# A change to a kernel

A Trainium2 kernel in Tile. Each change is traced through the code before it is run; then its result is given, and at the end why.

## The inputs

From the reference program:

~~~python
D_MODEL = 1024
BATCH = 1
SEQ = 2048
DEPTH = 1
D_MIX = D_MODEL
CONV_CH = D_MIX // 2
CONV_WIDTH = 31
FOX_HEADS = 8
FOX_HEAD_DIM = 64
FOX_WIDTH = FOX_HEADS * FOX_HEAD_DIM
Q_BLOCK = 128
N_MEM = 256
MEM_HEADS = 4
MEM_HEAD_DIM = 128
MEM_INNER = MEM_HEADS * MEM_HEAD_DIM
D_FF = 4 * D_MODEL
EPS = 1e-6
NEG_INF = -1e30
IN_COLS = 2 * CONV_CH + 3 * FOX_WIDTH + FOX_HEADS
kernel_name = "hymba_conformer_fox_sandwich_memory"
_drawn_inputs = setup_inputs
def setup_inputs(seed: int = 0) -> dict:
    key = jax.random.key(seed)
    ks = jax.random.split(key, 24)
    nrm = lambda k, shape, fan_in: jax.random.normal(k, shape, jnp.float32) * (fan_in ** -0.5)
    gain = lambda k, shape: 1.0 + 0.05 * jax.random.normal(k, shape, jnp.float32)
    small = lambda k, shape: 0.02 * jax.random.normal(k, shape, jnp.float32)
    L = DEPTH
    return {
        "x": jax.random.normal(ks[0], (BATCH, SEQ, D_MODEL), jnp.float32),
        "mem": jax.random.normal(ks[1], (BATCH, N_MEM, D_MODEL), jnp.float32),
        "norm_mix_pre": gain(ks[2], (L, D_MODEL)),
        "norm_mix_post": gain(ks[3], (L, D_MODEL)),
        "w_in": nrm(ks[4], (L, D_MODEL, IN_COLS), D_MODEL),
        "b_forget": jax.random.uniform(ks[5], (L, FOX_HEADS), jnp.float32, 1.0, 5.0),
        "conv_w": nrm(ks[6], (L, CONV_WIDTH, CONV_CH), CONV_WIDTH),
        "conv_b": small(ks[7], (L, CONV_CH)),
        "conv_ln_g": gain(ks[8], (L, CONV_CH)),
        "conv_ln_b": small(ks[9], (L, CONV_CH)),
        "w_out": nrm(ks[10], (L, D_MIX, D_MODEL), D_MIX),
        "norm_mem_pre": gain(ks[11], (L, D_MODEL)),
        "norm_mem_post": gain(ks[12], (L, D_MODEL)),
        "norm_memkv": gain(ks[13], (L, D_MODEL)),
        "w_mq": nrm(ks[14], (L, D_MODEL, MEM_INNER), D_MODEL),
        "w_mk": nrm(ks[15], (L, D_MODEL, MEM_INNER), D_MODEL),
        "w_mv": nrm(ks[16], (L, D_MODEL, MEM_INNER), D_MODEL),
        "w_mo": nrm(ks[17], (L, MEM_INNER, D_MODEL), MEM_INNER),
        "norm_mlp_pre": gain(ks[18], (L, D_MODEL)),
        "norm_mlp_post": gain(ks[19], (L, D_MODEL)),
        "w_up": nrm(ks[20], (L, D_MODEL, D_FF), D_MODEL),
        "w_down": nrm(ks[21], (L, D_FF, D_MODEL), D_FF),
    }
def setup_inputs(seed=0):
    import zlib
    import numpy as np
    out = dict(_drawn_inputs(seed))
    spreads = {}
    factors = {'conv_ln_b': 4.148}
    for name, (base, spread) in spreads.items():
        noise = np.random.default_rng([zlib.crc32(name.encode()), seed]).standard_normal(out[name].shape)
        drawn = base * np.exp(spread * noise) if base else spread * noise
        out[name] = __import__('jax').numpy.asarray(drawn.astype(out[name].dtype))
    for name, factor in factors.items():
        out[name] = (out[name] * factor).astype(out[name].dtype)
    return out
~~~

## The kernel

This version passes the check below. Parts that the changes do not touch are left out, as marked.

~~~python
from contextlib import ExitStack, contextmanager
import numpy as np
import concourse.bass as bass
import concourse.tile as tile
from concourse import mybir
from concourse._compat import with_exitstack
from concourse.masks import make_identity
F32 = mybir.dt.float32
F32R = mybir.dt.float32r
AF = mybir.ActivationFunctionType
ALU = mybir.AluOpType
AX = mybir.AxisListType
PSUM = bass.MemoryType.PSUM
DRAM = bass.MemoryType.DRAM
P = 128
S = 2048
D = 1024
KT = D // P
TC = 512
NCH = S // TC
HALF = 1024
NH = 8
DH = 64
CONV = 31
PAD = CONV - 1
CCH = 512
NMEM = 256
MH = 4
DFF = 4096
EPS = 1e-6
NEG = -1e30
# ... lines 32 to 46 stand in the diff
    pinned = False
    def __init__(self, tc, engine):
        self.tc, self.engine = tc, engine
    def __getattr__(self, name):
        op = getattr(self.engine, name)
        def issue(*args, **kw):
            ins = op(*args, **kw)
# ... lines 54 to 57 left out
class Trunk:
    def __init__(self, ctx, tc, ins, out):
# ... lines 60 to 67 left out
        self.sb = pool("sb")
        self.pp = pool("ps", space=PSUM)
        self.dr = pool("dr", space=DRAM)
    def _t(self, pool, shape, dt, tag, bufs, name):
        self.n += 1
        return pool.tile(shape, dt, name=f"{name}_{self.n}", tag=tag, bufs=bufs)
    def tile(self, tag, shape, dt=F32, name="t"):
        return self._t(self.sb, shape, dt, tag, BUFS[tag], name)
    def ps(self, tag, shape=(P, TC)):
        return self._t(self.pp, list(shape), F32, tag, BUFS[tag], tag)
    def st(self, shape, dt=F32, name="st"):
        return self._t(self.sb, shape, dt, "st", 12, name)
    def dram(self, shape, dt=F32, name="d"):
        self.n += 1
        return self.dr.tile(shape, dt, name=f"{name}_{self.n}", tag=f"{name}_{self.n}")
# ... lines 83 to 88 left out
    def load(self, dst, src):
        self.nc.gpsimd.dma_start(dst, src)
    def store(self, dst, src):
        self.nc.sync.dma_start(dst, src)
    def add(self, out, a, b):
        self.v.tensor_tensor(out=out, in0=a, in1=b, op=ALU.add)
    def mul(self, out, a, b):
        self.v.tensor_tensor(out=out, in0=a, in1=b, op=ALU.mult)
    def split(self, hi, lo, x):
        self.a.copy(hi, x)
        self.v.tensor_tensor(out=lo, in0=x, in1=hi.bitcast(F32), op=ALU.subtract)
    def scaled_split(self, hi, lo, x, s):
        self.a.activation(hi, x, AF.Copy, scale=s)
        self.v.scalar_tensor_tensor(
            out=lo, in0=x, scalar=s, in1=hi.bitcast(F32), op0=ALU.mult, op1=ALU.subtract)
    def weight(self, src, shape, into=None, g=MAIN):
        with self.ahead(SCHED["hw"]):
            raw = self.tile("wr", [P] + shape, F32, "wr")
            self.nc.sync.dma_start(raw, src)
            if into is None:
# ... lines 109 to 111 left out
            self.split(hi, lo, raw)
        return hi, lo
    def wtiles(self, src, g=MAIN):
        wh, wl = self.weight(src, [KT, P], g=g)
        return [(wh[:, k], wl[:, k]) for k in range(KT)]
    def mm3(self, ps, lhs, rhs, first=True, last=True):
        mm = self.nc.tensor.matmul
        n = len(lhs)
        for j, ((ah, al), (bh, bl)) in enumerate(zip(lhs, rhs)):
# ... lines 121 to 123 left out
    def square_sum(self, ss, x, first, tag):
# ... lines 125 to 129 left out
        self.add(ss, ss, sq)
    def token_mean(self, ss, mean):
        n = ss.shape[1] // P
        ps = self.ps("stat")
# ... lines 134 to 136 left out
    def token_rstd(self, ss, mean):
        n = ss.shape[1] // P
        r = self.st([P, 4], name="rstd")[:, :n]
        self.a.activation(r, self.token_mean(ss, mean), AF.Sqrt, bias=self.eps, scale=1.0)
        self.v.reciprocal(r, r)
        return r
    def spread(self, r):
        n = r.shape[1]
        ps = self.ps("stat")
        for t in range(n):
            self.nc.tensor.matmul(ps[:, t * P : (t + 1) * P], r[:, t : t + 1].to_broadcast([P, P]), self.ident,
                                  start=True, stop=True)
        return ps[:, : n * P]
    @staticmethod
    def ktiles(hl):
        his, los = hl
        return [(his[k // 4][:, k % 4], los[k // 4][:, k % 4]) for k in range(KT)]
    def pair8(self, w, name, tags):
        ts = [self.tile(tag, [P, 4, w], F32R, name) for tag in tags]
        return ts[0::2], ts[1::2]
# ... lines 157 to 164 stand in the diff
        self.v.memset(self.mean_d, 1.0 / D)
        self.v.memset(self.mean_c, 1.0 / CCH)
        self.eps = ct([P, 1], "eps")
        self.v.memset(self.eps, EPS)
        self.a.activation(self.st([P, 1], name="warm"), self.eps, AF.Sqrt)
        self.g = ct([P, 7, KT], "gains")
        self.cw = ct([P, 4, CONV], "convw")
        self.cvec = ct([P, 3, 4], "cvec")
# ... lines 173 to 183 stand in the diff
        self.d_k = [[self.dram([2, 2, DH, HALF], name="dk") for _ in range(2)] for _ in range(4)]
        self.d_q = [[self.dram([2, 2, DH + 2, TC], name="dq") for _ in range(NCH)] for _ in range(4)]
# ... lines 186 to 191 stand in the diff
        self.d_x1 = [self.dram([P, KT, TC], name="dx1") for _ in range(NCH)]
        self.d_x2 = [self.dram([P, KT, TC], name="dx2") for _ in range(NCH)]
    def setup_late(self):
        nc, i = self.nc, self.i
        self.load(self.cw, i["conv_w"])
        self.load(self.cvec, i["cvec"])
        self.load(self.bf, i["b_forget"])
        z = self.tile("vs", [P, PAD], name="zpad")
        self.v.memset(z, 0.0)
        for t in range(4):
            self.store(self.d_u[t][:, :PAD], z)
        one = self.tile("mu", [NH, 2 * TC], name="one")
        self.v.memset(one, 1.0)
        for h in range(2):
            self.load(self.d_kx[h][:, 2], one[:, :HALF])
        for t in range(4):
            for c in range(NCH):
                self.load(self.d_q[t][c][:, :, DH:].rearrange("e l o t -> (e l) o t"),
                          one[:4].rearrange("p (o t) -> p o t", o=2))
        self.v.memset(self.wf.bitcast(F32), 0.0)
        raw = self.tile("vs", [P, KT, NH], name="wfraw")
        self.load(raw, i["w_f"])
        yield 1
        self.a.copy(self.wf[:, :, 0:NH], raw)
        self.v.tensor_tensor(out=self.wf[:, :, 32 : 32 + NH], in0=raw,
                                in1=self.wf[:, :, 0:NH].bitcast(F32), op=ALU.subtract)
    def mem_load(self):
        m = self.tile("bk", [P, KT, NMEM], name="mem")
        self.load(m, self.i["mem"].rearrange("k p t -> p k t"))
        return m[:, :4], m[:, 4:]
    def x_load(self, c, dma, tag, parts=2):
        xs = [self.tile(tag, [P, 4, TC], name="x") for _ in range(2)]
        n = KT // parts
        for k in range(0, KT, n):
            dma(xs[k // 4][:, k % 4 : k % 4 + n],
                self.i["x"][k : k + n, :, c * TC : (c + 1) * TC].rearrange("k p t -> p k t"))
        return xs
    def normed(self, xs, g, w, stag, out=None, tags=None):
        ss = self.tile(stag, [P, w], name="nss")
        for k in range(KT):
            self.square_sum(ss, xs[k // 4][:, k % 4], k == 0, stag)
# ... lines 233 to 237 left out
        sp = self.halves(out, xs, w, tags) if tags else iter(())
        for k in range(KT):
            x = xs[k // 4][:, k % 4]
            self.v.scalar_tensor_tensor(out=x, in0=x, scalar=g[:, k : k + 1], in1=r,
                                        op0=ALU.mult, op1=ALU.mult)
            if k % 2:
                if k > 1:
                    next(sp, None)
                yield 1.2
        for _ in sp:
            pass
    def halves(self, out, xs, w, tags):
        hl = self.pair8(w, "h", tags)
        out.extend(self.ktiles(hl))
        for k in range(0, KT, 2):
            sl = slice(k % 4, k % 4 + 2)
            self.split(hl[0][k // 4][:, sl], hl[1][k // 4][:, sl], xs[k // 4][:, sl])
            yield 1.2
    def memory(self):
# ... lines 257 to 259 left out
        yield from self.normed(m, self.g[:, 3], NMEM, "bs", mt, ["bu", "bp"] * 2)
        mk = self.tile("bk", [P, MH, 2, NMEM], F32R, name="mk")
        for h in range(MH):
            w = self.wtiles(i["w_mk"][h], SIDE)
            ps = self.ps("pt")
            self.mm3(ps[:, :NMEM], w, mt)
            self.split(mk[:, h, 0], mk[:, h, 1], ps[:, :NMEM])
            yield 2.6
        self.store(self.d_mk, mk.bitcast(F32))
        mv = self.tile("bk", [P, 2, 2, MH * P], F32R, name="mv")
        pss = [self.ps("sc") for _ in range(2)]
        for q in range(4):
            wh, wl = self.weight(i["w_mv"][q], [2, MH * P], g=SIDE)
            for t in range(2):
                sl = slice(t * P, (t + 1) * P)
# ... lines 275 to 281 left out
    def mix_in(self, h, ht, late, after):
# ... lines 283 to 298 left out
        for b in range(2):
            wv = []
            for q in range(2):
                wv.append([self.tile("mu", [P, 4, 256], F32R, name="wv") for _ in range(2)])
                self.weight(i["w_v"][b, q], [4, 256], wv[q])
            wk = [(wv[k // 4][0][:, k % 4], wv[k // 4][1][:, k % 4]) for k in range(KT)]
            for t in range(8):
                sl = slice((t % 4) * P, (t % 4 + 1) * P)
                ps = self.ps("mm")
                self.mm3(ps[:, :256], [(a[:, sl], bb[:, sl]) for a, bb in ht[t // 4]], wk)
                v = self.tile("ms", [P, 4, 2, DH], F32R, name="v")
                pv = ps[:, :256].rearrange("p (h d) -> p h d", d=DH)
# ... lines 311 to 327 left out
            sig = self.tile("ms", [P, TC], name="sig")
# ... lines 329 to 345 left out
            o = self.tile("mu", [P, 2, TC], F32R, name="qk")
# ... lines 347 to 352 left out
    def conv_push(self, c, t):
        box = {}
        def tap(w):
            cw = self.cw[:, t, w : w + 1]
            if w == 0:
                box["u"] = u = self.tile("vs", [P, PAD + TC], name="cu")
                self.load(u, self.d_u[t][:, c * TC : (c + 1) * TC + PAD])
                box["a"] = a = self.tile("vs", [P, TC], name="acc")
                self.v.tensor_scalar(out=a, in0=u[:, :TC], scalar1=cw, scalar2=self.cvec[:, 0, t : t + 1],
                                     op0=ALU.mult, op1=ALU.add)
            else:
                a = box["a"]
                ins = self.v.scalar_tensor_tensor(out=a, in0=box["u"][:, w : w + TC], scalar=cw, in1=a,
                                                  op0=ALU.mult, op1=ALU.add)
                self.tc.keep_in_program_order(ins)
            if w == CONV - 1:
                self.store(self.d_cu[c][:, t], a)
        for w in range(CONV):
            self.bg.append((c, 0.66, lambda w=w: tap(w)))
    def conv_norm(self, a, tag):
        tot = self.tile(tag, [P, TC], name="tot")
        self.add(tot, a[:, 0], a[:, 1])
        self.add(tot, tot, a[:, 2])
        self.add(tot, tot, a[:, 3])
        yield SCHED["y4"]
        mu = self.ps("stat")
        self.nc.tensor.matmul(mu, self.ones[:, 0:1].to_broadcast([P, P]), tot, start=True, stop=True)
        ss = self.tile(tag, [P, TC], name="lss")
        for t in range(4):
            self.v.scalar_tensor_tensor(out=a[:, t], in0=mu, scalar=-1.0 / CCH, in1=a[:, t],
                                        op0=ALU.mult, op1=ALU.add)
# ... lines 384 to 388 left out
        for t in range(4):
            self.mul(a[:, t], a[:, t], r)
            self.a.activation(a[:, t], a[:, t], AF.Silu, bias=self.cvec[:, 2, t : t + 1],
                              scale=self.cvec[:, 1, t : t + 1])
            yield SCHED["y4"]
    def gate(self, h, ht):
        nc = self.nc
        W = HALF
        z, e, u, ln = [self.tile("mu", [NH, W], name="gate") for _ in range(4)]
        for j in range(2):
            ps = self.ps("mm")
            for k in range(KT):
                xh, xl = ht[j][k]
                nc.tensor.matmul(ps[: 32 + NH], self.wf[:, k], xh, start=k == 0, stop=False)
                nc.tensor.matmul(ps[: 32 + NH], self.wf[:, k], xl, start=False, stop=k == KT - 1)
            sl = slice(j * TC, (j + 1) * TC)
            self.a.copy(e[:, sl], ps[32 : 32 + NH])
            self.v.scalar_tensor_tensor(
                out=z[:, sl], in0=ps[:NH], scalar=self.bf, in1=e[:, sl], op0=ALU.add, op1=ALU.add)
            yield 3.5
        self.a.activation(e, z, AF.Abs)
        self.a.activation(e, e, AF.Exp, scale=-1.0)
        self.v.tensor_scalar(out=u, in0=e, scalar1=1.0, scalar2=None, op0=ALU.add)
        self.v.scalar_tensor_tensor(out=e, in0=u, scalar=-1.0, in1=e, op0=ALU.add, op1=ALU.subtract)
        self.a.activation(ln, u, AF.Ln)
        self.v.reciprocal(u, u)
        self.mul(e, e, u)
        self.v.tensor_tensor(out=ln, in0=ln, in1=e, op=ALU.subtract)
        self.v.tensor_scalar(out=z, in0=z, scalar1=0.0, scalar2=None, op0=ALU.min)
        self.v.tensor_tensor(out=ln, in0=ln, in1=z, op=ALU.subtract)
        self.v.tensor_tensor_scan(
            out=u, data0=self.ones[:NH, 0:1].to_broadcast([NH, W]), data1=ln,
            initial=0.0 if h == 0 else self.carry, op0=ALU.mult, op1=ALU.add)
        if h == 0:
            self.a.copy(self.carry, u[:, W - 1 : W])
        self.split(e.bitcast(F32R), z.bitcast(F32R), u)
        self.store(self.d_kx[h][:, 0], e)
        self.store(self.d_kx[h][:, 1], z)
    def attend(self, c):
        nc = self.nc
        peaks, sums = [], []
        for hd in range(NH):
            T = {}
# ... lines 432 to 457 stand in the diff
            yield g, w, slice(g * HALF, g * HALF + w)
    def peaks(self, c, hd, T):
        nc = self.nc
        t, e = hd // 2, hd % 2
        L = TC * (c + 1)
        T["kb"] = kb = self.tile("bk", [P, L], F32R, name="kb")
        for g, w, sl in self.halves_of(L):
            self.load(kb[:DH, sl], self.d_k[t][g][e, 0, :, :w])
            self.load(kb[DH : DH + 3, sl], self.d_kx[g][hd, :, :w])
        q1 = self.tile("bq", [P, TC], F32R, name="q1")
        self.load(q1[: DH + 2], self.d_q[t][c][e, 0])
        mx = self.st([P, 4, 4], name="mx")
        for t4 in range(4):
            Lt = c * TC + (t4 + 1) * P
            for n, k0 in enumerate(range(0, Lt, TC)):
                w = min(TC, Lt - k0)
                ps = self.ps("sc")
                nc.tensor.matmul(ps[:, :w], q1[: DH + 2, t4 * P : (t4 + 1) * P], kb[: DH + 2, k0 : k0 + w],
                                 start=True, stop=True)
                if k0 + w == Lt:
                    self.v.tensor_tensor_reduce(
                        out=ps[:, :w], in0=ps[:, :w], in1=self.mask[:, TC - w :], op0=ALU.add, op1=ALU.max,
                        scale=1.0, scalar=-3e38, accum_out=mx[:, t4, n : n + 1])
                else:
                    self.v.tensor_reduce(mx[:, t4, n : n + 1], ps, axis=AX.X, op=ALU.max)
                yield 0.23 * w / TC
            if t4 == 1:
                T["ka"] = ka = self.tile("bk", [P, L], F32R, name="ka")
                T["v"] = v = self.tile("bk", [P, L // P, P], F32R, name="vv")
                T["q"] = q = self.tile("bu", [P, 2, TC], F32R, name="q")
                for g, w, sl in self.halves_of(L):
                    self.load(ka[:, sl], self.d_k[t][g][e, :, :, :w].rearrange("l d t -> (l d) t"))
                    self.load(v[:, 8 * g : 8 * g + w // P], self.d_v[g][hd, :, : w // P])
                for r in range(2):
                    self.load(q[r * DH : (r + 1) * DH, 0], self.d_q[t][c][e, 0, :DH])
                self.load(q[: DH + 2, 1], self.d_q[t][c][e, 1])
        nm = self.st([P, 4], name="nm")
        self.v.tensor_reduce(nm, mx[:, :, : c + 1], axis=AX.X, op=ALU.max, negate=True)
        ps = self.ps("stat")
        nc.tensor.transpose(ps[:4, :P], nm, self.ident)
        mr = self.tile("row", [4, P], F32R, name="mr")
        self.a.copy(mr, ps[:4, :P])
        self.store(self.d_m[c][hd], mr.bitcast(F32))
        self.load(T["q"][DH + 2 : DH + 3, 1], self.d_m[c][hd].rearrange("a b -> (a b)")[None])
    def values(self, c, hd, T):
        nc = self.nc
        e = hd % 2
# ... lines 505 to 550 stand in the diff
    def residual(self, ys, ss, xs, dst):
        r = self.token_rstd(ss, self.mean_d)
        yield 1.5
        r = self.spread(r)
        yield 1
        for k in range(KT):
            y = ys[k // 2][:, k % 2]
            self.mul(y, y, r)
            self.add(y, y, xs[k // 4][:, k % 4])
# ... lines 560 to 577 stand in the diff
                          self.d_rs[c].rearrange("(t e) n -> e t n", e=2)[e : e + 1, 2 * b : 2 * b + 2]
                          .to_broadcast([DH, 2, TC]))
        yield 1
# ... lines 581 to 593 stand in the diff
            ps = self.ps(g["ps"])
            self.mm3(ps, w, kt)
            self.take_y(ps, ys, f, self.g[:, 1], ss, g["s"])
            yield 5.2
        xs = self.x_load(c, self.load, g["k"])
        yield from self.residual(ys, ss, xs, self.d_x1[c])
        h2 = self.pair8(TC, "h2", [g["k"]] * 4)
        s2 = self.tile(g["s"], [P, TC], name="s2s")
        for k in range(KT):
            x = ys[k // 2][:, k % 2]
            self.scaled_split(h2[0][k // 4][:, k % 4], h2[1][k // 4][:, k % 4], x, self.g[:, 2, k : k + 1])
            self.square_sum(s2, x, k == 0, g["s"])
            yield SCHED["y2"]
        sc = self.token_rstd(s2, self.mean_d)
        self.v.tensor_scalar(out=sc, in0=sc, scalar1=float(P) ** -0.5, scalar2=None, op0=ALU.mult)
        yield from self.cross(c, h2, sc, g)
# ... lines 610 to 622 stand in the diff
            self.split(*q2[f], ps)
            yield 5.2
        mk = self.tile(g["k"], [P, MH, 2, NMEM], F32R, name="mk2")
        self.load(mk, self.d_mk)
        mv = self.tile(g["k"], [P, 2, 2, MH * P], F32R, name="mv2")
        self.load(mv, self.d_mv)
        o2 = [self.tile(g["k"], [P, 2, 2, TC], F32R, name="mo") for _ in range(2)]
        os = []
        pend = None
        for hd in range(MH + 1):
            if hd < MH:
                qh, ql = q2[hd]
                p = self.tile(g["u"], [P, 4, NMEM], name="mp")
                rsum = self.st([P, 4], name="rsum")
                for a in range(2):
                    ps = self.ps(g["ps"])
                    for b in range(2):
                        qsl = slice((2 * a + b) * P, (2 * a + b + 1) * P)
                        self.mm3(ps[:, b * NMEM : (b + 1) * NMEM], [(qh[:, qsl], ql[:, qsl])],
                                 [(mk[:, hd, 0], mk[:, hd, 1])])
                    mx = self.st([P, 2], name="mmx")
                    self.v.tensor_reduce(mx, ps.rearrange("p (b m) -> p b m", b=2), axis=AX.X, op=ALU.max)
                    self.v.scalar_tensor_tensor(out=mx, in0=mx, scalar=-1.0, in1=sc[:, 2 * a : 2 * a + 2],
                                                   op0=ALU.mult, op1=ALU.mult)
                    for b in range(2):
                        t = 2 * a + b
                        self.a.activation(p[:, t], ps[:, b * NMEM : (b + 1) * NMEM], AF.Exp,
                                             bias=mx[:, b : b + 1], scale=sc[:, t : t + 1],
                                             accum_out=rsum[:, t : t + 1])
                    yield 0.7
                self.v.reciprocal(rsum, rsum)
# ... lines 654 to 657 left out
            if pend is not None:
                pp, ph = pend
                pts = []
                for m in range(2):
                    ps = self.ps(g["tp"])
                    for t in range(4):
                        nc.tensor.transpose(ps[:, t * P : (t + 1) * P], pp[:, t, m * P : (m + 1) * P], self.ident)
                    pt = self.tile(g["u2"], [P, 2, TC], F32R, name="mpt")
                    self.split(pt[:, 0], pt[:, 1], ps)
                    pts.append((pt[:, 0], pt[:, 1]))
                    yield 0.6
                ps = self.ps(g["pv"])
                dsl = slice(ph * P, (ph + 1) * P)
                self.mm3(ps, [(mv[:, m, 0, dsl], mv[:, m, 1, dsl]) for m in range(2)], pts)
                o = o2[ph // 2][:, ph % 2]
                self.split(o[:, 0], o[:, 1], ps)
                os.append((o[:, 0], o[:, 1]))
# ... lines 675 to 681 stand in the diff
            self.load(xs[b], self.d_x1[c][:, 4 * b : 4 * b + 4])
        for f2 in range(4):
            wh, wl = self.weight(i["w_mo"][f2], [2, MH, P], g=g)
            for e in range(2):
                f = 2 * f2 + e
                ps = self.ps(g["ps"])
                self.mm3(ps, [(wh[:, e, k], wl[:, e, k]) for k in range(MH)], os)
# ... lines 689 to 702 stand in the diff
        r4 = self.tile("row", [P, 4], name="r2")
# ... lines 704 to 710 stand in the diff
        ht, r4 = self.h3.pop(c)
        ys = [self.tile("mk", [P, 4, TC], name="yacc") for _ in range(2)]
        ssy = r2 = None
        def up(f):
            hid = self.tile("mu", [P, 2, TC], F32R, name="hid")
            w = self.wtiles(i["w_up"][f])
            ps = self.ps("mm")
            self.mm3(ps, w, ht)
            r = self.tile("ms", [P, TC], name="relu")
            self.a.activation(r, ps, AF.Relu)
            self.a.activation(r, r, AF.Square)
            self.split(hid[:, 0], hid[:, 1], r)
# ... lines 723 to 725 left out
        for f in range(5):
            hids.append(up(f))
            next(before, None)
            next(before, None)
            yield 5.2
        for _ in before:
            pass
        for blk in range(nb):
            cur, hids = hids[:4], hids[4:]
            if blk == nb - 1 and c == NCH - 1:
                yield from self.finale(c, cur, ys, r4)
                return
            if blk == nb - 1:
                r2 = self.tile("ms", [P, TC], name="r2b")
                self.a.copy(r2, self.spread(r4))
                ssy = self.tile("ms", [P, TC], name="ssy")
            for o2 in range(4):
                wh, wl = self.weight(i["w_down"][blk, o2], [2, 4, P])
                for e in range(2):
                    o = 2 * o2 + e
                    ps = self.ps("mm")
                    self.mm3(ps, [(wh[:, e, k], wl[:, e, k]) for k in range(4)], cur)
                    y = ys[o // 4][:, o % 4]
                    if blk == 0:
                        self.a.copy(y, ps)
                    else:
                        self.add(y, ps, y)
                    if blk == nb - 1:
                        self.mul(y, y, r2)
                        self.square_sum(ssy, y, o == 0, "ms")
                if blk == nb - 1:
                    for _ in range(3):
                        next(ahead, None)
                yield 5.2
            for f in range(4 * blk + 5, min(4 * blk + 9, DFF // P)):
                hids.append(up(f))
                yield 5.2
        for _ in ahead:
            pass
        self.fin[c] = (ys, ssy)
    def finale(self, c, cur, ys, r4):
        ws = []
        for o2 in range(4):
            w = self.tile("bk", [P, 2, 2, 4, P], F32R, name="wlast")
            ws.append(self.weight(self.i["w_down"][DFF // 512 - 1, o2], [2, 4, P], (w[:, 0], w[:, 1])))
        r2 = self.tile("ms", [P, TC], name="r2b")
# ... lines 772 to 783 stand in the diff
                yield
        prior = iter(())
        for b in range(TC // QB):
            sl = slice(b * QB, (b + 1) * QB)
            ssy = self.tile("ms", [P, QB], name="ssy")
            for o in range(KT):
                wh, wl = ws[o // 2]
                ps = self.ps("mm")[:, :QB]
                self.mm3(ps, [(wh[:, o % 2, k], wl[:, o % 2, k]) for k in range(4)],
                         [(h[:, sl], l[:, sl]) for h, l in cur])
                y = ys[o // 4][:, o % 4, sl]
                self.add(y, ps, y)
                self.mul(y, y, r2[:, sl])
                self.square_sum(ssy, y, o == 0, "ms")
                next(prior, None)
                yield 2.6
            for _ in prior:
                pass
            prior = out(sl, ssy)
        for _ in prior:
            pass
    def mlp_out(self, c):
        nc = self.nc
# ... lines 807 to 824 stand in the diff
            yield 1
    def conv_flush(self, c):
        while self.bg and self.bg[0][0] <= c:
            with self.ahead(-SCHED["hb"]):
                self.bg.pop(0)[2]()
    def background(self, t):
        while self.bg and self.tb < t:
            _, cost, fn = self.bg.pop(0)
            self.tb += cost
            with self.ahead(-SCHED["hb"]):
                fn()
    def steps(self, gen, ahead):
        gen = iter(gen)
        while True:
            p = self.tc.cur_priority
            self.tc.cur_priority = p - int(ahead)
            c = next(gen, 0)
# ... lines 842 to 845 left out
    def drive(self, main, side=(), ratio=1.0, bg=0.0, drain=True):
# ... lines 847 to 850 left out
        for c in main:
            tm += c
            while ts < tm * ratio:
                s = next(side, 0)
                if s is None:
# ... lines 856 to 859 left out
            self.background((tm + ts) * bg)
        for s in side if drain else ():
            if s is None:
                break
            ts += s
            self.background((tm + ts) * bg)
    def run(self):
# ... lines 867 to 873 stand in the diff
        tags = ["mk"] * 4, ["mk", "mk", "bk", "bk"]
        n0 = self.normed(xs, self.g[:, 0], TC, "ms", h[0], tags[0])
        xs = [xs] + [None] * 3
        def norm(c, *to):
            xs[c] = self.x_load(c, nc.sync.dma_start if c == 1 else self.load, "bk")
            yield 1
            yield from self.normed(xs[c], self.g[:, 0], TC, "ms" if c == 1 else "bs", *to)
        def side():
            yield from self.memory()
            yield from norm(2)
            yield from norm(3)
        def halves(c):
            yield from self.halves(h[c], xs[c], TC, tags[c % 2])
        Engine.pinned = True
        late = self.setup_late()
        next(late)
        next(n0)
        n1 = norm(1, h[1], tags[1])
        m0 = self.mix_in(0, h[:2], n1, halves(2))
        next(m0)
        next(n0)
        next(n0)
        next(n0)
        next(m0)
        next(n1)
        self.drive(n0)
        self.drive(late)
        next(n1)
        for _ in range(4):
            next(m0)
        Engine.pinned = False
        self.drive(m0, side(), ratio=SCHED["r0"], bg=SCHED["a0"])
        done = set()
# ... lines 907 to 916 stand in the diff
            while c not in done:
                next(side, None)
            yield from self.mlp_prep(c)
        m1 = self.mix_in(1, h[2:], halves(3), prep(0))
        self.drive(m1, side, ratio=SCHED["a1"], bg=SCHED["b1"], drain=False)
        self.drive(self.mlp(0, (), prep(1)), side, ratio=SCHED["m0"], bg=SCHED["bm"], drain=False)
        self.drive(self.mlp(1, self.mlp_out(0), prep(2)), side, ratio=SCHED["m1"], bg=SCHED["bm"], drain=False)
# ... lines 924 to 926 left out
def trunk_kernel(ctx: ExitStack, tc: tile.TileContext, *args):
    ins = dict(zip(_NAMES, args))
# ... lines 929 to 931 left out
def _layout(a):
# ... lines 933 to 938 left out
    L = {}
    L["x"] = f["x"].T.reshape(KT, P, S)
    L["mem"] = f["mem"].T.reshape(KT, P, NMEM)
    L["gains"] = np.stack([vec(f[n]) for n in (
        "norm_mix_pre", "norm_mix_post", "norm_mem_pre", "norm_memkv", "norm_mem_post",
        "norm_mlp_pre", "norm_mlp_post")], axis=1)
# ... lines 945 to 947 left out
    L["w_f"] = w[:, 2560:].reshape(KT, P, NH).transpose(1, 0, 2)
    L["b_forget"] = f["b_forget"].reshape(NH, 1)
    L["conv_w"] = f["conv_w"].reshape(CONV, 4, P).transpose(2, 1, 0)
    L["cvec"] = np.stack([vec(f[n]) for n in ("conv_b", "conv_ln_g", "conv_ln_b")], axis=1)
# ... lines 952 to 959 left out
def kernel(**inputs):
    import concourse.bacc as bacc
    from concourse.bass_utils import run_bass_kernel_spmd
    nc = bacc.Bacc("TRN2", target_bir_lowering=False, num_devices=1)
    arrays, args = {}, []
    for name, a in _layout(inputs).items():
        arrays[f"in_{name}_dram"] = a
        args.append(nc.dram_tensor(f"in_{name}_dram", a.shape, mybir.dt.from_np(a.dtype), kind="ExternalInput").ap())
    args.append(nc.dram_tensor("out_0_dram", (KT, P, S), F32, kind="ExternalOutput").ap())
# ... lines 969 to 973 left out
~~~

## The check

Each version is built for the chip and then run in the instruction-level simulator with its race detector on. The run must end, and the outputs must be finite and agree with the reference within bounds. A version can fail by a data race, a semaphore race, a deadlock, NaN or inf, wrong values, a read of memory that it has not written, or a refusal by the build. The simulator fills memory that was never written with NaN and refuses most reads of bytes that still belong to an earlier tile. Tile gives a tile its slot at its first write; tiles of one tag take their slots in the order in which the code first writes them, while other ready work may be reordered; a deadlock over slots is found when the kernel is built. The race detector takes semaphore waits and drains, with what follows from them, as order. Queue order serves between TensorE's matmuls and transposes, except in the row-tile case below; on another engine it does not order a compute instruction's write after an earlier compute instruction's read, whatever the distance. It also counts as data races, when nothing orders them, two engines on one PSUM bank and 32-partition quadrant, reads included; two matmuls from different row tiles of one tiling mode into one bank and quadrant; and two Pool instructions in which different Q7 cores both read or both write the same 16 partitions, the cores being counted from each operand's start partition. A wait on an engine's compute instruction covers its earlier compute instructions. Most reads of SBUF or PSUM bytes last written under another tensor's name are refused, padding included.

## Change 1, to the kernel above

~~~diff
--- before.py
+++ after.py
@@ -32,15 +32,14 @@
 QB = 256
 BUFS = {
     "wr": 2, "wh": 2, "wl": 2, "xh": 1, "xl": 1,
-    "mk": 6, "bk": 7,
-    "mu": 5, "bu": 2, "bp": 2,
+    "mk": 6, "bk": 6,
+    "mu": 5, "bu": 2, "bp": 4,
     "ms": 4, "bs": 3, "bq": 2, "ba": 2, "vs": 3,
     "row": 2,
     "mm": 2, "sc": 2, "pt": 2, "o": 1, "stat": 1,
 }
 MAIN = dict(k="mk", u="mu", u2="mu", s="ms", ps="mm", tp="mm", pv="mm", w=("wh", "wl"))
-SIDE = dict(k="bk", u="bu", u2="bp", s="bs", ps="sc", tp="pt", pv="o", w=("xh", "xl"))
-FIRST = dict(SIDE, rb="bu", y1="bp", q1=("bq", "ba"))
+SIDE = dict(k="bk", u="bp", u2="bp", s="bs", ps="sc", tp="pt", pv="o", w=("xh", "xl"))
 SCHED = dict(hw=135, hb=117, hs=62.8, hm=39.2, r0=0.243, a0=0.35, a1=1.16, b1=0.186, m0=0.85, m1=0.986, m2=1.12,
            bm=0.161, y1=3.05, y2=2.3, y3=2.97, y4=1.95)
 class Engine:
@@ -157,8 +156,11 @@
     def setup(self):
         nc, i = self.nc, self.i
         ct = lambda shape, name, dt=F32: self.cpool.tile(shape, dt, name=name)
-        self.ident = ct([P, P], "ident")
-        make_identity(nc, self.ident)
+        self.identr = ct([P, P], "identr", F32R)
+        self.ident = self.identr.bitcast(F32)
+        tmp = self.tile("ba", [P, P], name="itmp")
+        make_identity(nc, tmp)
+        self.a.copy(self.identr, tmp)
         self.ones = ct([P, 1], "ones")
         self.v.memset(self.ones, 1.0)
         self.mean_d, self.mean_c = ct([P, 1], "mean_d"), ct([P, 1], "mean_c")
@@ -173,11 +175,18 @@
         self.bf = ct([NH, 1], "bf")
         self.wf = ct([P, KT, 32 + NH], "wf", F32R)
         self.carry = ct([NH, 1], "carry")
+        self.onesr = ct([P, P], "onesr", F32R)
+        self.v.memset(self.onesr.bitcast(F32), 1.0)
         self.mask = ct([P, TC], "mask")
         nc.gpsimd.memset(self.mask, 0.0)
         nc.gpsimd.affine_select(out=self.mask[:, TC - P :], in_=self.mask[:, TC - P :], pattern=[[-1, P]],
                                 compare_op=ALU.is_ge, fill=NEG, base=0, channel_multiplier=1)
-        self.rs = {c: ct([P, NH, 4], f"rs{c}") for c in range(NCH)}
+        self.maskr = ct([P, P], "maskr", F32R)
+        tmp = self.tile("ba", [P, P], name="mtmp")
+        nc.gpsimd.memset(tmp, 0.0)
+        nc.gpsimd.affine_select(out=tmp, in_=tmp, pattern=[[1, P]], compare_op=ALU.is_ge, fill=NEG, base=0,
+                                channel_multiplier=-1)
+        self.a.copy(self.maskr, tmp)
         self.d_u = [self.dram([P, PAD + S], name="du") for _ in range(4)]
         self.d_cu = [self.dram([P, 4, TC], name="dcu") for _ in range(NCH)]
         self.d_att = [self.dram([4, P, TC], name="datt") for _ in range(NCH)]
@@ -186,6 +195,7 @@
         self.d_kx = [self.dram([NH, 3, HALF], name="dkx") for _ in range(2)]
         self.d_m = [[self.dram([4, P], name="dm") for _ in range(NH)] for _ in range(NCH)]
         self.d_v = [self.dram([NH, P, 8, P], name="dv") for _ in range(2)]
+        self.d_sum = [self.dram([NH, TC], name="dsum") for _ in range(NCH)]
         self.d_rs = [self.dram([NH, TC], name="drs") for _ in range(NCH)]
         self.d_mk = self.dram([P, MH, 2, NMEM], name="dmk")
         self.d_mv = self.dram([P, 2, 2, MH * P], name="dmv")
@@ -432,26 +442,20 @@
             peaks.append(self.peaks(c, hd, T))
             sums.append(self.values(c, hd, T))
         n = 4 * (c + 1)
-        def chain(gens):
-            for g in gens:
-                yield from g
-        p1, p2 = chain(peaks), chain(sums)
-        for _ in range(n + 4):
-            cost = next(p1, None)
-            if cost is not None:
+        yield from peaks[0]
+        for hd in range(NH):
+            nxt = peaks[hd + 1] if hd + 1 < NH else iter(())
+            for step, cost in enumerate(sums[hd]):
                 yield cost
-        for cost in p2:
-            yield cost
-            cost = next(p1, None)
-            if cost is not None:
-                yield cost
-        flat = self.rs[c].rearrange("p a b -> p (a b)")
-        self.v.reciprocal(flat, flat)
-        ps = self.ps("stat")
-        nc.tensor.transpose(ps[:32, :P], flat, self.ident)
-        rt = self.tile("bs", [32, P], name="rt")
-        self.a.copy(rt, ps[:32, :P])
-        self.store(self.d_rs[c].rearrange("a (b c) -> (a b) c", c=P), rt)
+                for _ in range(2 if step >= n // 4 else 0):
+                    cost = next(nxt, None)
+                    if cost is not None:
+                        yield cost
+            yield from nxt
+        rt = self.tile("bs", [P, NH * 4], name="rt")
+        self.load(rt, self.d_sum[c].rearrange("a (b c) -> (a b) c", c=NH * 4))
+        self.v.reciprocal(rt, rt)
+        self.store(self.d_rs[c].rearrange("a (b c) -> (a b) c", c=NH * 4), rt)
     def halves_of(self, L):
         for g in range((L + HALF - 1) // HALF):
             w = min(HALF, L - g * HALF)
@@ -505,46 +509,50 @@
         ka, kb, v, q = T["ka"], T["kb"], T["v"], T["q"]
         nk = 4 * (c + 1)
         o = self.ps("o")
-        acc = None
-        prev = None
-        for j in range(nk + 1):
-            cur = None
-            if j < nk:
-                q0 = max(j - 4 * c, 0) * P
-                js = slice(j * P, (j + 1) * P)
-                ps = self.ps("pt")
-                nc.tensor.matmul(ps[:, q0:], ka[:, js], q[:, 0, q0:], start=True, stop=False)
-                nc.tensor.matmul(ps[:, q0:], kb[: DH + 3, js], q[: DH + 3, 1, q0:], start=False, stop=True)
-                p = self.tile("ba" if j == 0 else "bs", [P, TC], name="p")
-                self.a.activation(p[:, q0:], ps[:, q0:], AF.Exp)
-                if j >= 4 * c:
-                    dg = p[:, q0 : q0 + P]
-                    nc.gpsimd.affine_select(out=dg, in_=dg, pattern=[[1, P]], compare_op=ALU.is_ge, fill=0.0,
-                                            base=0, channel_multiplier=-1)
-                pp = self.tile("bp", [P, 2, TC], F32R, name="pp")
-                self.split(pp[:, 0, q0:], pp[:, 1, q0:], p[:, q0:])
-                if j == 0:
-                    acc = p
-                else:
-                    nc.gpsimd.tensor_tensor(out=acc[:, q0:], in0=acc[:, q0:], in1=p[:, q0:], op=ALU.add)
-                cur = (j, q0, pp)
-            if prev is not None:
-                k, z, pp = prev
-                for l in range(2):
-                    nc.tensor.matmul(o[:, z:], v[:, k], pp[:, l, z:], start=k == 0 and l == 0,
-                                     stop=k == nk - 1 and l == 1)
-            prev = cur
-            if j < nk:
-                yield 0.9 * (TC - q0) / TC
-        ps = self.ps("stat")
-        for t in range(4):
-            nc.tensor.matmul(ps[:, t : t + 1], acc[:, t * P : (t + 1) * P], self.ones, start=True, stop=True)
-        self.a.copy(self.rs[c][:, hd], ps[:, :4])
+        acc = self.tile("ba", [P, TC], name="acc")
+        queue = []
+        def product():
+            k, z, pp = queue.pop(0)
+            for l in range(2):
+                nc.tensor.matmul(o[:, z:], v[:, k], pp[:, l, z:], start=k == 0 and l == 0,
+                                 stop=k == nk - 1 and l == 1)
+        for j in range(nk):
+            q0 = max(j - 4 * c, 0) * P
+            js = slice(j * P, (j + 1) * P)
+            diag = j >= 4 * c
+            ps = self.ps("pt")
+            nc.tensor.matmul(ps[:, q0:], ka[:, js], q[:, 0, q0:], start=True, stop=False)
+            nc.tensor.matmul(ps[:, q0:], kb[: DH + 3, js], q[: DH + 3, 1, q0:], start=False, stop=not diag)
+            if diag:
+                nc.tensor.matmul(ps[:, q0 : q0 + P], self.identr, self.maskr, start=False, stop=True)
+            pp = self.tile("bp", [P, 2, TC], F32R, name="pp")
+            self.a.activation(pp[:, 0, q0:], ps[:, q0:], AF.Exp)
+            self.a.activation(ps[:, q0:], ps[:, q0:], AF.Exp)
+            self.v.tensor_tensor(out=pp[:, 1, q0:], in0=ps[:, q0:], in1=pp[:, 0, q0:].bitcast(F32),
+                                 op=ALU.subtract)
+            if j == 0:
+                self.v.tensor_copy(acc, ps)
+            else:
+                self.add(acc[:, q0:], ps[:, q0:], acc[:, q0:])
+            queue.append((j, q0, pp))
+            if len(queue) > 2:
+                product()
+            yield 0.9 * (TC - q0) / TC
+        while queue:
+            product()
+        sp = self.tile("bp", [P, 2, TC], F32R, name="sp")
+        self.split(sp[:, 0], sp[:, 1], acc)
         tmp = self.tile("bs", [P, TC], name="otmp")
         mine, other = slice(e * DH, (e + 1) * DH), slice((1 - e) * DH, (2 - e) * DH)
         self.a.copy(tmp[mine], o[other])
         self.add(tmp[mine], o[mine], tmp[mine])
         self.store(self.d_att[c][hd // 2, mine], tmp[mine])
+        ps = self.ps("stat")
+        for l in range(2):
+            nc.tensor.matmul(ps, self.onesr, sp[:, l], start=l == 0, stop=l == 1)
+        row = self.tile("bs", [1, TC], name="srow")
+        self.a.copy(row, ps[:1])
+        self.store(self.d_sum[c][hd : hd + 1], row)
     def take_y(self, ps, ys, f, g, ss, tag):
         self.a.activation(ys[f // 2][:, f % 2], ps, AF.Copy, scale=g[:, f : f + 1])
         self.square_sum(ss, ps, f == 0, tag)
@@ -560,18 +568,16 @@
             if k % 2:
                 self.store(dst[:, k - 1 : k + 1], ys[k // 2])
             yield SCHED["y1"]
-    def pairs(self, g, role, name):
-        if role in g and role != "k":
-            return [self.tile(g[role], [P, 2, TC], name=name) for _ in range(2)]
-        y = self.tile(g["k"], [P, 4, TC], name=name)
-        return [y[:, 0:2], y[:, 2:4]]
+    def pairs(self, tag, n, name, dt=F32):
+        return [self.tile(tag, [P, 2, TC], dt, name=name) for _ in range(n)]
     def mix_out(self, c, g):
         nc, i = self.nc, self.i
         cu = self.tile(g["k"], [P, 4, TC], name="cu")
         self.load(cu, self.d_cu[c])
-        at = self.tile(g["k"], [P, 4, TC], name="at")
-        self.load(at, self.d_att[c].rearrange("t p n -> p t n"))
-        rb = self.pairs(g, "rb", "rb")
+        at = self.pairs("bp", 2, "at")
+        for b in range(2):
+            self.load(at[b], self.d_att[c][2 * b : 2 * b + 2].rearrange("t p n -> p t n"))
+        rb = self.pairs("bu", 2, "rb")
         for e in range(2):
             for b in range(2):
                 self.load(rb[b][e * DH : (e + 1) * DH],
@@ -581,13 +587,14 @@
         yield from self.conv_norm(cu, g["s"])
         hl = self.pair8(TC, "cat", [g["k"]] * 4)
         for b in range(2):
-            if b == 1:
-                for k in range(2):
-                    self.mul(at[:, 2 * k : 2 * k + 2], at[:, 2 * k : 2 * k + 2], rb[k])
-            self.split(hl[0][b], hl[1][b], (cu, at)[b])
+            for k in range(2):
+                sl = slice(2 * k, 2 * k + 2)
+                if b == 1:
+                    self.mul(at[k], at[k], rb[k])
+                self.split(hl[0][b][:, sl], hl[1][b][:, sl], at[k] if b else cu[:, sl])
             yield SCHED["y3"]
         kt = self.ktiles(hl)
-        ys = self.pairs(g, "k", "y") + self.pairs(g, "y1", "y")
+        ys = self.pairs("bp", 4, "y")
         ss = self.tile(g["s"], [P, TC], name="ss")
         for f in range(KT):
             w = self.wtiles(i["w_out"][f], g)
@@ -610,13 +617,9 @@
     def cross(self, c, h2, sc, g):
         nc, i = self.nc, self.i
         kt = self.ktiles(h2)
-        q2 = []
+        q2 = [[q[:, 0], q[:, 1]] for q in self.pairs("bu", 2, "mq", F32R)]
+        q2 += [[self.tile(t, [P, TC], F32R, name="mq") for t in ("bq", "ba")] for _ in range(2)]
         for f in range(MH):
-            if f == 2 and "q1" in g:
-                q2 += [[self.tile(t, [P, TC], F32R, name="mq") for t in g["q1"]] for _ in range(2)]
-            elif f % 2 == 0:
-                mq = self.tile(g["k"], [P, 2, 2, TC], F32R, name="mq")
-                q2 += [[mq[:, h, 0], mq[:, h, 1]] for h in range(2)]
             w = self.wtiles(i["w_mq"][f], g)
             ps = self.ps(g["ps"])
             self.mm3(ps, w, kt)
@@ -675,7 +678,7 @@
                 yield 1.5
             if hd < MH:
                 pend = (p, hd)
-        ys = self.pairs(g, "k", "y2") + self.pairs(g, "y1", "y2")
+        ys = self.pairs("bp", 4, "y2")
         ss = self.tile(g["s"], [P, TC], name="ss2")
         xs = [self.tile(g["k"], [P, 4, TC], name="x1") for _ in range(2)]
         for b in range(2):
@@ -689,14 +692,13 @@
                 self.take_y(ps, ys, f, self.g[:, 4], ss, g["s"])
                 yield 2.6
         yield from self.residual(ys, ss, xs, self.d_x2[c])
-        self.x2[c] = ys
     def mlp_prep(self, c):
         nc = self.nc
-        xs = self.x2[c]
         hl = self.pair8(TC, "h3", ["mk"] * 4)
         ss = self.tile("ms", [P, TC], name="ss3")
+        fetch = self.x2_fetch(c)
         for k in range(KT):
-            x = xs[k // 2][:, k % 2]
+            x = fetch(k)
             self.scaled_split(hl[0][k // 4][:, k % 4], hl[1][k // 4][:, k % 4], x, self.g[:, 5, k : k + 1])
             self.square_sum(ss, x, k == 0, "ms")
             yield 1.3
@@ -704,7 +706,17 @@
         self.v.tensor_scalar(out=r4, in0=self.token_mean(ss, self.mean_d), scalar1=EPS, scalar2=None, op0=ALU.add)
         self.v.reciprocal(r4, r4)
         self.h3[c] = (self.ktiles(hl), r4)
-        self.kept = self.x2.pop(c)
+    def x2_fetch(self, c, sl=slice(0, TC)):
+        xs = []
+        def load(k):
+            xs.append(self.tile("ms", [P, sl.stop - sl.start], name="x2r"))
+            self.load(xs[k], self.d_x2[c][:, k, sl])
+        load(0)
+        def fetch(k):
+            if k + 1 < KT:
+                load(k + 1)
+            return xs[k]
+        return fetch
     def mlp(self, c, before=(), ahead=()):
         nc, i = self.nc, self.i
         before, ahead = iter(before), iter(ahead)
@@ -772,12 +784,14 @@
         self.a.copy(r2, self.spread(r4))
         def out(sl, ssy):
             r = self.spread(self.token_rstd(ssy, self.mean_d))
+            fetch = self.x2_fetch(c, sl)
             yield
             for f in range(KT):
+                x = fetch(f)
                 y = ys[f // 4][:, f % 4, sl]
                 self.v.scalar_tensor_tensor(out=y, in0=y, scalar=self.g[:, 6, f : f + 1], in1=r,
                                             op0=ALU.mult, op1=ALU.mult)
-                self.add(y, y, self.kept[f // 2][:, f % 2, sl])
+                self.add(y, y, x)
                 if f % 2:
                     dst = self.out[f - 1 : f + 1, :, c * TC + sl.start : c * TC + sl.stop]
                     self.store(dst.rearrange("k p t -> p k t"), ys[f // 4][:, f % 4 - 1 : f % 4 + 1, sl])
@@ -807,18 +821,13 @@
         ys, ssy = self.fin.pop(c)
         r = self.spread(self.token_rstd(ssy, self.mean_d))
         yield 1
-        xs = []
-        def fetch(f):
-            xs.append(self.tile("ms", [P, TC], name="x2r"))
-            self.load(xs[f], self.d_x2[c][:, f])
-        fetch(0)
+        fetch = self.x2_fetch(c)
         for f in range(KT):
-            if f + 1 < KT:
-                fetch(f + 1)
+            x = fetch(f)
             y = ys[f // 4][:, f % 4]
             self.v.scalar_tensor_tensor(out=y, in0=y, scalar=self.g[:, 6, f : f + 1], in1=r,
                                            op0=ALU.mult, op1=ALU.mult)
-            self.add(y, y, xs[f])
+            self.add(y, y, x)
             if f % 2:
                 self.store(self.out[f - 1 : f + 1, :, c * TC : (c + 1) * TC].rearrange("k p t -> p k t"),
                            ys[f // 4][:, f % 4 - 1 : f % 4 + 1])
@@ -867,7 +876,7 @@
         nc = self.nc
         self.bg = []
         self.setup()
-        self.h3, self.x2, self.fin = {}, {}, {}
+        self.h3, self.fin = {}, {}
         xs = self.x_load(0, nc.sync.dma_start, "mk", 4)
         nc.sync.dma_start(self.g, self.i["gains"])
         h = [[] for _ in range(NCH)]
@@ -907,10 +916,8 @@
         def tail():
             for c in range(NCH):
                 yield from self.attend(c)
-                while self.x2:
-                    yield None
                 self.conv_flush(c)
-                yield from self.mix_out(c, FIRST if c == 0 else SIDE)
+                yield from self.mix_out(c, SIDE)
                 done.add(c)
         side = tail()
         def prep(c):
~~~

### Trace

1. Diff in order.
 - BUFS: `bk` 7→6, `bp` 2→4; FIRST removed, SIDE `u` becomes `bp`.
 - setup: `identr`, `onesr`, `maskr` added, `rs` dropped, two `ba` temporaries; `d_sum` added in DRAM.
 - attend: peaks(hd+1) interleaved with values(hd); row sums go through `d_sum`.
 - values: mask added by a matmul into `pt`, exp written twice, `acc` on Vector, queue of `pp` tiles, sum through `onesr` into `stat`.
 - pairs/mix_out/cross: `at`, `y`, `y2` in `bp`; `rb` and half of `mq` in `bu`; the rest of `mq` in `bq`/`ba`.
 - mlp_prep, finale, mlp_out: x2 is reloaded from `d_x2` into `ms` tiles by `x2_fetch`, one load ahead; `self.x2` and `self.kept` go.
 - run: FIRST is no longer used.

2. Space, bytes per partition. Weights `wr,wh,wl,xh,xl`: 8×4096 = 32768. `mk` 49152, `bk` 49152, `mu` 20480, `bu` 8192, `bp` 16384, `ms` 8192, `bs` 6144, `bq` 4096, `ba` 4096. `vs` 3×2176 = 6528, `row` 1024, `st` 768. Constants: identr 512, ones and means 96, eps 32, gains 224, cw 512, cvec 64, bf 32, wf 1280, carry 32, mask 2048, onesr 512, maskr 512, together 5856. The total is 212832 against about 208 KiB. It just fits, on the printed tags.

3. Setup operands. `make_identity(nc, tmp)` and then `self.a.copy(self.identr, tmp)` write every byte of identr before use; 1.0 is exact in F32R. `self.ident` is a view of the same tile. `maskr` is 0 where column ≥ row, else -1e30, the keep condition of the old affine_select. All are written under their own names. Closed.

4. values, c=0, j=0: q0=0, diag. Two matmuls write ps[:,0:512], the third adds the mask on columns 0:128 with start=False, so by the Trainium skill's PSUM page it accumulates on set bits. Columns 128:512 never see stop=True; is a read of them refused? `o` already ends with a stop only on columns 384:512 and is read whole in the passing version, and that page says `last_mm` has no observable effect. j=3: q0=384, the mask covers the whole remainder. `tensor_copy(acc, ps)` at j=0 covers 512 columns, later adds cover q0 onwards. Each Vector operation has one PSUM input and writes SBUF.

5. Slots in values: the queue reaches 3 `pp` before `product()` pops one, so 3 of 4 `bp`; `sp` follows all products. c=3: nk=16, the same count. The sum matmul gives the column sum on every partition; `row` [1,512] goes to `d_sum[c][hd]`. After eight heads, `rt` [128,32] matches (8·16, 32) on both DRAM views. Written before read, and the same element order for `d_rs`.

6. attend: `bk` holds ka, kb, v of two heads = 6. During mix_in(1), h[3] holds two more. Can ka(hd+1) wait for ever? It waits for values(hd), whose remaining work takes only `bp`, `bs`, `ba` and PSUM, so it proceeds. For c=0, steps 1 to 3 call nxt six times and peaks gives four yields, so the transpose through `stat` comes before the sum's `stat`, without needing ka. No cycle.

7. mix_out and cross on `bk`, beside h[3]'s two: cu + first hl pair = 3, then cu is free and hl is 4: total 6. xs follows the w_out matmuls, h2 follows the residual, mk2/mv2 follow the mq matmuls, then o2 gives 4+2. `bp`: at 2, then y 4 once at is split; in cross two `mp` and two `mpt` = 4; y2 after them. These counts close.

8. `ms` has 4 slots, unchanged. mlp_prep: `fetch = self.x2_fetch(c)` first writes x2r0; `fetch(0)` writes x2r1; `square_sum(ss, x, True, "ms")` first writes ss3. For k=1, `fetch(1)` writes x2r2 first, and then `square_sum` needs its temporary, given that its partly omitted body takes `sq` from the `tag` argument and ends in `self.add(ss, ss, sq)`. Alone this is ss3, x2r1, x2r2, sq = 4, which just fits.

9. Is mlp_prep ever alone? `self.drive(self.mlp(0, (), prep(1)), ...)` passes it as `ahead`, and the last block of mlp(0) calls `next(ahead, None)` three times after each o2. Before those calls `r2` and `ssy` are tiles of `ms`: r2 is written by `self.a.copy(r2, self.spread(r4))`, ssy at o=0. In code order the first writes are: r2, ssy, sq(o=1), x2r0, x2r1, ss3, x2r2, sq(k=1), x2r3, sq(k=2), then sq(o=2), and on. The old mlp_prep read x2 from its kept tiles: r2, ssy, ss3, sq = 4.

10. By hand: sq(o=1) is freed, leaving r2, ssy, x2r0, x2r1: full. ss3 waits. Could r2 leave? Its readers are `self.mul(y, y, r2)` for o=0..7, which need matmul results and y but no further `ms` tile, so in the best order all eight run early and r2 leaves. ss3 enters, x2r0 is consumed and freed, x2r2 takes its slot. Held: ssy, ss3, x2r1, x2r2.

11. Next in tag order is sq(k=1). Who can free a slot? x2r1 is still to be squared into that same sq. x2r2 is squared at k=2 into sq(k=2), later in the order. ss3 waits on both. ssy is read by mlp_out(0) only after the sums for o=2..7, whose sq tiles come later still. All four holders wait on tiles behind sq(k=1). The cycle closes even in the most favourable order; it does not depend on data or timing.

12. Finale, c=3, b=1: r2, ssy, x(f), x(f+1) = 4; x(f) is consumed by `self.add(y, y, x)` with no new `ms` tile, so this moves on. mlp_out holds x(f), x(f+1) plus a relu tile, as before.

13. Weighing: numbers and PSUM use in attention hold, space is tight but sums inside. The `ms` tag needs five live tiles in mlp_prep(1) inside mlp(0)'s last block and has four, with first writes held to code order. That is met when the kernel is built, before any simulated result. The one unseen point is that `sq` is a tile of the passed tag. The forecast is a slot deadlock.

Verdict before the run: it deadlocks (chance of passing: 14 in 100).

### Result

The version deadlocked.

~~~text
DeadlockException: Deadlock detected!
Tile q1_2249_12288 (needed by I-12289, InstDMACopy from kernel.py::89) is waiting for a slot of tag 'bq' of pool 'sb' (bufs=2); all of that tag's slots are held by q1_2112_11661, q1_2179_11960.
Tile wh_2151_11827 (needed by I-11829, InstTensorCopy from kernel.py::52) is waiting for a slot of tag 'wh' of pool 'sb' (bufs=2); all of that tag's slots are held by wh_2096_11575, wh_2124_11702.
Tile sq_1976_11065 (needed by I-11066, InstActivation from kernel.py::52) is waiting for a slot of tag 'ms' of pool 'sb' (bufs=4); all of that tag's slots are held by ss3_1972_11053, ssy_1961_11008, x2r_1974_11056, x2r_1975_11061.
Tile pt_2107_11636 (needed by I-11637, InstMatmult from kernel.py::524) is waiting for a slot of tag 'pt' of pool 'ps' (bufs=2); all of that tag's slots are held by pt_2090_11560, pt_2105_11628.
Tile wr_2213_12106 (needed by I-12107, InstDMACopy from kernel.py::106) is waiting for a slot of tag 'wr' of pool 'sb' (bufs=2); all of that tag's slots are held by wr_2150_11825, wr_2186_11982.
Tile acc_2271_12369 (needed by I-12370, InstTensorScalarPtr from kernel.py::52) is waiting for a slot of tag 'vs' of pool 'sb' (bufs=3); all of that tag's slots are held by acc_1906_10761, cu_1905_10759, cu_2270_12367.
Tile sc_2118_11680 (needed by I-11681, InstMatmult from kernel.py::479) is waiting for a slot of tag 'sc' of pool 'ps' (bufs=2); all of that tag's slots are held by sc_2114_11664, sc_2115_11667.
Tile kb_2178_11955 (needed by I-11956, InstDMACopy from kernel.py::89) is waiting for a slot of tag 'bk' of pool 'sb' (bufs=6); all of that tag's slots are held by ka_2055_11406, ka_2134_11761, kb_2028_11286, kb_2111_11656, vv_2056_11407, vv_2135_11762.
Tile q_2203_12061 (needed by I-12066, InstDMACopy from kernel.py::89) is waiting for a slot of tag 'bu' of pool 'sb' (bufs=2); all of that tag's slots are held by q_2057_11408, q_2136_11763.
[cut]
~~~

## Trying a fix

Steps 8 to 11 found it. `sq_1976` is the temporary for k=1; `ss3_1972`, `ssy_1961`, `x2r_1974` and `x2r_1975` are step 11's four holders of `ms`, with r2 already gone. The other printed waits are taken as backlog; the list is cut.

~~~diff
--- before.py
+++ after.py
@@ -697,9 +697,13 @@
         hl = self.pair8(TC, "h3", ["mk"] * 4)
         ss = self.tile("ms", [P, TC], name="ss3")
-        fetch = self.x2_fetch(c)
         for k in range(KT):
-            x = fetch(k)
+            x = self.tile("ms", [P, TC], name="x2r")
+            self.load(x, self.d_x2[c][:, k])
             self.scaled_split(hl[0][k // 4][:, k % 4], hl[1][k // 4][:, k % 4], x, self.g[:, 5, k : k + 1])
-            self.square_sum(ss, x, k == 0, "ms")
+            if k == 0:
+                self.a.activation(ss, x, AF.Square)
+            else:
+                self.a.activation(x, x, AF.Square)
+                self.add(ss, ss, x)
             yield 1.3
         r4 = self.tile("row", [P, 4], name="r2")
~~~

mlp_prep now holds only ss3 and one x2r, squared in place after scaled_split has read it. With r2 and ssy that makes four `ms` tiles, the old count, without needing r2 to leave. Between steps only ss3 stays. x2_fetch still serves mlp_out and finale, where each x is consumed without a new `ms` tile. No space is added. The risk is a fault hidden so far in the reshuffled `bk` or `bp` tags, the space total or the numbers. Chance of passing: 77 in 100.

The patched version passed the check.

The run confirms that the build orders the patched version and that its outputs pass; it was not run on a chip. The patch cures the fault. It gives up the one-ahead load in `mlp_prep`, while `x2_fetch` keeps it in `finale` and `mlp_out`. Neither dropping that load nor squaring in place was tested alone. Giving the reloads a tag of their own with two of the four slots of `ms` would not do. The two slots left would be held by ssy and ss3 while sq(k=1) waits, and the space left does not hold another tile of 2048.

## Why change 1 failed

The rule that decides the case is the stated one that tiles of one tag are first written in code order. A tile that waits for a slot is served only if some holder can finish without a tile queued at or behind it.

Before the change, `x = xs[k // 2][:, k % 2]` read kept tiles that took nothing from `ms`, so the sums and their temporaries fitted its four slots.

The build stops while the instructions are being ordered, so no program exists and nothing reaches a chip.

The trace in hindsight. Steps 9 to 11 decided it, and they hold. Recounted: 212832 bytes in step 2 against about 208 KiB; six `nxt` calls against four yields in step 6. The name counter numbers the `tile()` calls: ss3, x2r0, x2r1, x2r2 and sq(k=1) take 1972 to 1976 in turn. The order of first writes is another one and comes from the code, as in step 9: ss3 is named first but is first written after x2r0 and x2r1. Step 12 leaves out the sq tile that `self.square_sum(ssy, y, o == 0, "ms")` takes between the steps of `out`. Its conclusion stands, because a reload that waits for that tile's slot gets it once `self.add(ss, ss, sq)` has run, which needs no further `ms` tile. r2 is absent from the holders, as step 10 derived. Steps 8 and 9 rested on the left-out body of `square_sum` for sq being an `ms` tile; the message settles that. The patched version keeps `bk` at 6 and `bp` at 4 and leaves attention, `mix_out` and `cross` as the change wrote them, so its pass bears out the closures of steps 3 to 7 and of step 12, and the space of step 2, in the simulator.

To carry over. When operands that stayed resident become prefetched tiles in a tag that accumulators and scratch tiles already share, list that tag's first writes across every interleaved generator in code order, and check at each waiting tile whether some holder can be released without a tile queued at or behind it.
